# A change to a kernel

A Trainium2 kernel in raw Bass. Each change is traced through the code before it is run; then its result is given, and at the end why.

## The reference

~~~python
import math
import jax, jax.numpy as jnp
from jax import lax
import numpy as np
D_MODEL = 1024
BATCH = 1
SEQ = 512
DEPTH = 1
CHUNK = 64
MIX_WIDTH = D_MODEL
HG_WIDTH = MIX_WIDTH // 2
CONV_WIDTH = MIX_WIDTH - HG_WIDTH
HG_EXPAND = 128
HG_HEADS = HG_WIDTH // HG_EXPAND
HG_DK = HG_EXPAND
HG_DV = HG_WIDTH // HG_HEADS
CONV_K = 3
N_MEM = 256
XA_HEADS = 4
XA_HEAD_DIM = D_MODEL // XA_HEADS
D_FF = ((8 * D_MODEL // 3 + 255) // 256) * 256
IN_COLS = 4 * HG_WIDTH + 3 * CONV_WIDTH
EPS = 1e-6
kernel_name = "hymba_hgrn2_shortconv_macaron_block"
def rmsnorm(x, g):
    xf = x.astype(jnp.float32)
    y = xf * lax.rsqrt(jnp.mean(xf * xf, axis=-1, keepdims=True) + EPS)
    return (y * g.astype(jnp.float32)).astype(x.dtype)
def swiglu(h, w_gu, w_down):
    gate, up = jnp.split(h @ w_gu, 2, axis=-1)
    return (jax.nn.silu(gate) * up) @ w_down
def hgrn2_chunkwise(q, log_f, k, v):
    B, T, H, DK = q.shape
    DV = v.shape[-1]
    n = T // CHUNK
    def to_chunks(a):
        return a.astype(jnp.float32).reshape(B, n, CHUNK, H, a.shape[-1]).transpose(1, 0, 3, 2, 4)
    qc, lfc, kc, vc = to_chunks(q), to_chunks(log_f), to_chunks(k), to_chunks(v)
    causal = jnp.tril(jnp.ones((CHUNK, CHUNK), dtype=bool))
    def step(S, inp):
        qb, lfb, kb, vb = inp
        b = jnp.cumsum(lfb, axis=2)
        diff = b[:, :, :, None, :] - b[:, :, None, :, :]
        decay = jnp.exp(jnp.where(causal[None, None, :, :, None], diff, -jnp.inf))
        attn = jnp.einsum('bhtk,bhtsk,bhsk->bhts', qb, decay, kb)
        o = attn @ vb + jnp.einsum('bhtk,bhkv->bhtv', qb * jnp.exp(b), S)
        b_last = b[:, :, -1:, :]
        S_new = jnp.exp(b_last[:, :, 0, :])[..., None] * S + jnp.einsum(
            'bhsk,bhsv->bhkv', kb * jnp.exp(b_last - b), vb)
        return S_new, o
    S0 = jnp.zeros((B, H, DK, DV), jnp.float32)
    _, o = lax.scan(step, S0, (qc, lfc, kc, vc))
    return o.transpose(1, 0, 3, 2, 4).reshape(B, T, H, DV)
def causal_dwconv(u, w):
    C = u.shape[-1]
    return lax.conv_general_dilated(
        u, w.astype(u.dtype)[:, None, :], window_strides=(1,), padding=[(CONV_K - 1, 0)],
        dimension_numbers=('NWC', 'WIO', 'NWC'), feature_group_count=C)
def token_mixing(h, w_in, lb, hg_norm, conv_w, conv_norm, w_out):
    B, T, _ = h.shape
    p = h @ w_in
    q, fz, i, g, gb, gc, u = jnp.split(
        p, np.cumsum([HG_WIDTH] * 4 + [CONV_WIDTH] * 2).tolist(), axis=-1)
    lbf = lb.astype(jnp.float32)
    f = lbf + (1.0 - lbf) * jax.nn.sigmoid(fz.astype(jnp.float32))
    log_f = jnp.log(f)
    k = 1.0 - f
    shp = (B, T, HG_HEADS, HG_DK)
    o_hg = hgrn2_chunkwise(jax.nn.silu(q).reshape(shp), log_f.reshape(shp),
                           k.reshape(shp), i.reshape(B, T, HG_HEADS, HG_DV))
    o_hg = rmsnorm(o_hg.astype(h.dtype), hg_norm).reshape(B, T, HG_WIDTH) * jax.nn.silu(g)
    o_cv = rmsnorm(gb * causal_dwconv(gc * u, conv_w), conv_norm)
    return jnp.concatenate([o_hg, o_cv], axis=-1) @ w_out
def cross_attention(h, m, wq, wkv, wo):
    B, T, _ = h.shape
    M = m.shape[1]
    q = (h @ wq).reshape(B, T, XA_HEADS, XA_HEAD_DIM)
    k, v = jnp.split(m @ wkv, 2, axis=-1)
    k = k.reshape(B, M, XA_HEADS, XA_HEAD_DIM)
    v = v.reshape(B, M, XA_HEADS, XA_HEAD_DIM)
    s = jnp.einsum('bthd,bmhd->bhtm', q, k).astype(jnp.float32) * (1.0 / math.sqrt(XA_HEAD_DIM))
    pr = jax.nn.softmax(s, axis=-1).astype(v.dtype)
    o = jnp.einsum('bhtm,bmhd->bthd', pr, v).reshape(B, T, D_MODEL)
    return o @ wo
def setup_inputs(seed: int = 0) -> dict:
    key = jax.random.key(seed)
    ks = iter(jax.random.split(key, 32))
    def nrm(shape, scale):
        return jax.random.normal(next(ks), shape, jnp.float32) * scale
    def gain(shape):
        return 1.0 + nrm(shape, 0.02)
    L = DEPTH
    return {
        "x": nrm((BATCH, SEQ, D_MODEL), 1.0),
        "mem": nrm((BATCH, N_MEM, D_MODEL), 1.0),
        "ffn1_norm": gain((L, D_MODEL)),
        "ffn1_w_gu": nrm((L, D_MODEL, 2 * D_FF), D_MODEL ** -0.5),
        "ffn1_w_down": nrm((L, D_FF, D_MODEL), D_FF ** -0.5),
        "mix_norm": gain((L, D_MODEL)),
        "w_in": nrm((L, D_MODEL, IN_COLS), D_MODEL ** -0.5),
        "lb_logits": nrm((DEPTH + 1, HG_WIDTH), 0.5),
        "hg_norm": gain((L, HG_DV)),
        "conv_w": nrm((L, CONV_K, CONV_WIDTH), CONV_K ** -0.5),
        "conv_norm": gain((L, CONV_WIDTH)),
        "w_out": nrm((L, MIX_WIDTH, D_MODEL), MIX_WIDTH ** -0.5),
        "xa_norm": gain((L, D_MODEL)),
        "mem_norm": gain((L, D_MODEL)),
        "xa_wq": nrm((L, D_MODEL, D_MODEL), D_MODEL ** -0.5),
        "xa_wkv": nrm((L, D_MODEL, 2 * D_MODEL), D_MODEL ** -0.5),
        "xa_wo": nrm((L, D_MODEL, D_MODEL), D_MODEL ** -0.5),
        "ffn2_norm": gain((L, D_MODEL)),
        "ffn2_w_gu": nrm((L, D_MODEL, 2 * D_FF), D_MODEL ** -0.5),
        "ffn2_w_down": nrm((L, D_FF, D_MODEL), D_FF ** -0.5),
        "final_norm": gain((D_MODEL,)),
    }
def reference(x, mem, ffn1_norm, ffn1_w_gu, ffn1_w_down, mix_norm, w_in, lb_logits,
              hg_norm, conv_w, conv_norm, w_out, xa_norm, mem_norm, xa_wq, xa_wkv, xa_wo,
              ffn2_norm, ffn2_w_gu, ffn2_w_down, final_norm):
    lower_bounds = jnp.cumsum(jax.nn.softmax(lb_logits.astype(jnp.float32), axis=0), axis=0)
    for l in range(DEPTH):
        x = x + 0.5 * swiglu(rmsnorm(x, ffn1_norm[l]), ffn1_w_gu[l], ffn1_w_down[l])
        x = x + token_mixing(rmsnorm(x, mix_norm[l]), w_in[l], lower_bounds[l],
                             hg_norm[l], conv_w[l], conv_norm[l], w_out[l])
        x = x + cross_attention(rmsnorm(x, xa_norm[l]), rmsnorm(mem, mem_norm[l]),
                                xa_wq[l], xa_wkv[l], xa_wo[l])
        x = x + 0.5 * swiglu(rmsnorm(x, ffn2_norm[l]), ffn2_w_gu[l], ffn2_w_down[l])
    return rmsnorm(x, final_norm)
_drawn_inputs = setup_inputs
def setup_inputs(seed=0):
    import zlib
    import numpy as np
    out = dict(_drawn_inputs(seed))
    spreads = {}
    factors = {'ffn1_norm': 5.079,
     'lb_logits': 3.118,
     'hg_norm': 8.0,
     'conv_norm': 4.782,
     'xa_norm': 8.0,
     'mem_norm': 8.0,
     'ffn2_norm': 8.0,
     'final_norm': 2.952}
    for name, (base, spread) in spreads.items():
        noise = np.random.default_rng([zlib.crc32(name.encode()), seed]).standard_normal(out[name].shape)
        drawn = base * np.exp(spread * noise) if base else spread * noise
        out[name] = __import__('jax').numpy.asarray(drawn.astype(out[name].dtype))
    for name, factor in factors.items():
        out[name] = (out[name] * factor).astype(out[name].dtype)
    return out
~~~

## The kernel

This version passes the check below. Parts that the changes do not touch are left out, as marked.

~~~python
import concourse.bass as bass
from concourse import mybir
from contextlib import ExitStack
D = 1024
T = 512
KC = D // 128
FF = 2816
FC = FF // 128
HEADS = 4
CC = 4
M = 256
XH = 4
CHUNK = 128
NCH = T // CHUNK
TT = T // 128
EPS = 1e-6
HALVES = [slice(0, T // 2), slice(T // 2, T)]
SLOTS = 4
UNIT = 1024
# ... lines 20 to 26 stand in the diff
U_DOWN1 = U_FFN1 + N_UP
U_MIX = U_DOWN1 + N_DOWN
MIX_SLOTS = [("f", 0), ("q", 0), ("v", 0), ("v", 1), ("v", 2), ("v", 3),
# ... lines 30 to 52 left out
Q = T // 2
# ... lines 54 to 67 left out
def block_kernel(nc, w_all, x_t, mem_t, params, consts_mask, ident_d, out):
# ... lines 69 to 74 left out
    MULT, ADD, SUB = ALU.mult, ALU.add, ALU.subtract
    ctx = ExitStack()
    with ctx:
        def sb(name, shape, dt=f32, where=ctx):
            return where.enter_context(nc.sbuf_tensor(name, shape, dt))
        def sem(name):
            return ctx.enter_context(nc.semaphore(name))
# ... lines 82 to 87 left out
        rstd = sb("rstd", [128, T])
        acc = sb("acc", [128, T])
# ... lines 90 to 96 stand in the diff
        masks = sb("masks", [128, MASK_COLS], u8)
# ... lines 98 to 110 stand in the diff
            return ap.rearrange("p (k t) -> p k t", k=4)
        t_h = [by_k(tiles(zr, 2 * o, 2)) for o in range(4)]
# ... lines 113 to 121 left out
                return tiles(zr, j), tiles(zr, HID + j)
            return tiles(zr, NF + 2 * (j - NF)), tiles(zr, NF + 2 * (j - NF) + 1)
# ... lines 124 to 147 stand in the diff
        mh = sb("mh", [128, KC, M], f32r, kv_mem)
        ml = sb("ml", [128, KC, M], f32r, kv_mem)
# ... lines 150 to 165 left out
        score_bank = [ctx.enter_context(nc.psum_tensor(f"score{i}", [128, 512], f32)) for i in range(2)]
        o_bank = ctx.enter_context(nc.psum_tensor("o_bank", [128, 512], f32))
        n_bank = ctx.enter_context(nc.psum_tensor("n_bank", [128, 512], f32))
# ... lines 169 to 171 left out
        p1 = [rstd[:, 0:Q], rstd[:, Q:T]]
# ... lines 173 to 177 left out
        piece_hi = sem("piece_hi")
        piece_lo = sem("piece_lo")
# ... lines 180 to 185 stand in the diff
        x_gain = sem("x_gain")
        out_new = sem("out_new")
# ... lines 188 to 193 left out
        group_read = sem("group_read")
# ... lines 195 to 206 left out
        consts_ready = sem("consts_ready")
# ... lines 208 to 211 left out
        k_ready = sem("k_ready")
        act_out = sem("act_out")
        silu_done = sem("silu_done")
        lf_ready = sem("lf_ready")
        diff_ready = sem("diff_ready")
        exp_ready = sem("exp_ready")
        score_in = sem("score_in")
        score_done = sem("score_done")
        score_read = sem("score_read")
        kd_ready = sem("kd_ready")
        qd_ready = sem("qd_ready")
        kdT_ready = sem("kdT_ready")
        S_ready = sem("S_ready")
        o_done = sem("o_done")
# ... lines 226 to 273 left out
        DIFFS = len(LEVELS) + 1
        EXPS = DIFFS + 1
        FN = {s_: i for i, s_ in enumerate([s_ for s_ in MIX_SLOTS if s_[0] in "qfg"])}
# ... lines 277 to 281 left out
        for kind, i in MIX_SLOTS:
# ... lines 283 to 312 left out
        def x_slot(a):
            return 2 if a == 6 else a % 2
        def score_no(h, a):
            return NL * h + a
        block = ctx.enter_context(nc.Block())
        @block.sync
        def _(sp):
            sp.dma_start(par[:, :], params).then_inc(par_loaded, 16)
            for k in range(KC):
                sp.dma_start(x[:, k, :], x_t[k, :, :]).then_inc(x_loaded[k], 16)
                if k + 1 >= 2 and k + 1 < KC:
# ... lines 324 to 331 stand in the diff
                    for c in range(SLOTS):
                        sp.wait_ge(lo_ready, i * SLOTS + (c - SLOTS + 1))
                        sp.dma_start(raw[:, c, :], w_all[bass.ds(i * SLOTS + c, 1), :, :].rearrange("a p n -> p (a n)"))\
                          .then_inc(raw_loaded[c], 16)
            def pairs(u0, which):
                for j in range(ST[which]):
                    u, p = u0 + 2 * (PRE[which] + j), j % 2
                    if j < 2:
                        sp.wait_ge(lo_ready, u - 2)
                    else:
                        sp.wait_ge(sums_made, ST[0] * which + j - 1)
                        sp.wait_ge(a22_lo, ST[0] * which + j - 1)
                    sp.dma_start(raw[:, 2 * p + 1, :].rearrange("p (a n) -> p a n", a=2),
                                 w_all[u:u + 2, :, 0:T].rearrange("a p n -> p a n")).then_inc(raw_loaded[2 * p + 1], 16)
                    sp.dma_start(raw[:, 2 * p, :], w_all[u, :, :]).then_inc(raw_loaded[2 * p], 16)
                    sp.dma_start(a22[p], w_all[u + 1, :, T:2 * T]).then_inc(a22_loaded[p], 16)
                for c in range(SLOTS):
                    if c % 2 == 0:
                        sp.wait_ge(sums_made, ST[0] * which + ST[which] - 1 + c // 2)
                    sp.dma_start(raw[:, c, :], w_all[u0 + P_UNIT + c, :, :]).then_inc(raw_loaded[c], 16)
# ... lines 352 to 363 left out
        def _(pool):
            def lo(slot):
                for k in range(0, KC, 2):
                    two = slice(128 * k, 128 * k + 256)
                    ins = nc.gpsimd.tensor_tensor(wl[:, slot, two], raw[:, slot, two], wh[:, slot, two].bitcast(f32), SUB)
# ... lines 369 to 388 left out
        def _(act):
# ... lines 390 to 423 left out
            def link(ins):
                own[0] += 1
                ins.then_inc(act_step, 1)
                act.wait_ge(act_step, own[0])
# ... lines 428 to 588 left out
            for k in range(KC):
                ks = slice(128 * k, 128 * k + 128)
                if k > 0:
                    act.wait_ge(piece_loaded[k], 16)
                    ins = nc.scalar.activation(wh[:, :, ks], raw[:, :, ks], ACT.Copy)
                    if k < KC - 1:
                        ins.then_inc(piece_hi, 1)
                    else:
                        ins.then_inc(hi_ready, SLOTS)
                act.wait_ge(x_loaded[k], 16)
                nc.scalar.activation(xh[:, k, :], x[:, k, :], ACT.Copy, scale=pcol("ffn1", k)).then_inc(x_hi, 1)
# ... lines 600 to 602 left out
            act.wait_ge(consts_ready, 3)
            act.wait_ge(lb_diff, 1)
            nc.scalar.activation(lbs[:, 1:3, :], lbs[:, 1:3, :], ACT.Exp).then_inc(lb_exp, 1)
            ffn("ffn1", 0)
# ... lines 607 to 629 stand in the diff
                if kind == "N":
                    inverse_root(("N", h), osq[:, :], n_bank[:, :], 128)
                    act.wait_ge(cat_new, h + 1)
                    nc.scalar.activation(cat_h[:, h, :], onrm, ACT.Copy).then_inc(cat_hi, 1)
            for at, (kind, c) in enumerate(MIX_SLOTS):
                if at == 0:
                    inverse_root("mix", rstd[:, :], n_bank[:, :], D)
# ... lines 637 to 649 stand in the diff
                if at == len(MIX_SLOTS) - 2:
# ... lines 651 to 655 left out
            inverse_root("conv", osq[:, :], n_bank[:, :], 128 * CC)
# ... lines 657 to 678 left out
            for kind, i in XA_ORDER + [("T", 3), ("O", 3)]:
# ... lines 680 to 691 left out
                if kind == "S":
# ... lines 693 to 695 left out
                    for t in range(TT):
                        nc.scalar.activation(P[:, t, :], score_bank[t // 2][:, (t % 2) * M:(t % 2 + 1) * M], ACT.Exp,
                                             bias=smax[:, t:t + 1], scale=1.0 / 16, accum_out=ssum[:, t:t + 1])\
# ... lines 699 to 713 left out
            for h, bk in enumerate((n_bank, o_bank)):
# ... lines 715 to 718 left out
                nc.scalar.activation(rstd[:, HALVES[h]], rstd[:, HALVES[h]], ACT.Exp, scale=-0.5).then_inc(rms_ready, 1)
        @block.vector
        def _(dve):
            steps = [0]
            def link(ins):
                steps[0] += 1
                ins.then_inc(dve_step, 1)
                dve.wait_ge(dve_step, steps[0])
# ... lines 727 to 733 stand in the diff
            V_.memset(cols[:, :], 0.0).then_inc(c21_read, 2)
# ... lines 735 to 739 left out
            link(V_.tensor_tensor(lbs[:, 0, :], l0, l1, ALU.max))
            V_.tensor_tensor(lbs[:, 1, :], l0, lbs[:, 0, :], SUB)
            V_.tensor_tensor(lbs[:, 2, :], l1, lbs[:, 0, :], SUB).then_inc(lb_diff, 1)
# ... lines 743 to 775 left out
            def ffn(norm, which):
# ... lines 777 to 804 left out
                def t_make(o):
                    if o == 0:
                        dve.wait_ge(xn_new, KC * which + KC)
                        ins = V_.tensor_tensor(t_f[0], B11, B12, SUB)
                    elif o == 1:
                        dve.wait_ge(t_new, 4 * which + 1)
                        ins = V_.scalar_tensor_tensor(out=t_f[1], in0=t_f[0], scalar=-1.0, in1=B22, op0=MULT, op1=SUB)
                    elif o == 2:
                        ins = V_.tensor_tensor(t_f[2], B22, B12, SUB)
# ... lines 814 to 991 left out
            for k in range(KC):
# ... lines 993 to 999 left out
                ins = V_.tensor_tensor(wl[:, :, ks], raw[:, :, ks], wh[:, :, ks].bitcast(f32), SUB)
                if k < KC - 1:
                    ins.then_inc(piece_lo, 1)
                else:
                    ins.then_inc(lo_ready, SLOTS)
                dve.wait_ge(x_hi, k + 1)
                V_.scalar_tensor_tensor(out=xl[:, k, :], in0=x[:, k, :], scalar=pcol("ffn1", k),
                                        in1=xh[:, k, :].bitcast(f32), op0=MULT, op1=SUB).then_inc(x_lo, 1)
# ... lines 1008 to 1012 left out
            link(V_.tensor_tensor(lbs[:, 3, :], lbs[:, 1, :], lbs[:, 2, :], ADD))
# ... lines 1014 to 1069 stand in the diff
                if kind == "L":
                    if a == 0:
                        dve.wait_ge(k_ready, h + 1)
                        dve.wait_ge(silu_done, SN["q", h] + 1)
# ... lines 1074 to 1081 left out
                    factors(h, 2 * a)
                    factors(h, 2 * a + 1)
# ... lines 1084 to 1102 stand in the diff
                if kind == "S":
                    dve.wait_ge(n_done, N["S", h] + 1)
                    for c in range(NCH - 1):
                        u = n_bank[:, 128 * c:128 * c + 128]
                        if c == 0:
# ... lines 1108 to 1114 stand in the diff
                if kind == "N":
                    dve.wait_ge(rms_ready, R["N", h] + 1)
                    V_.tensor_tensor(onrm, o_bank[:, :], osq[:, :], MULT).then_inc(o_read, 1)
                    dve.wait_ge(o_read, h + 1)
                    dve.wait_ge(silu_done, SN["g", h] + 1)
                    V_.scalar_tensor_tensor(out=onrm, in0=onrm, scalar=pcol("hgn", 0),
                                            in1=gb[:, h % 2, :], op0=MULT, op1=MULT).then_inc(cat_new, 1)
                    dve.wait_ge(cat_hi, h + 1)
                    V_.tensor_tensor(cat_l[:, h, :], onrm, cat_h[:, h, :].bitcast(f32), SUB)\
                        .then_inc(cat_lo, 1)
            for at, (kind, c) in enumerate(MIX_SLOTS):
# ... lines 1126 to 1152 stand in the diff
                elif c == 3:
                    dve.wait_ge(unit_used, U_MIX + at + 1)
                    for t in range(TT):
                        V_.tensor_scalar(V[:, t, :], bank[(G_V + t) % 4][:, :], cols[:, t:t + 1], None, MULT)\
                            .then_inc(group_read, 1)
                for st in STEPS[at]:
# ... lines 1159 to 1173 stand in the diff
            dve.wait_ge(rms_ready, R["conv"] + 1)
            for c in range(CC + 1):
# ... lines 1176 to 1178 left out
                if c > 0:
                    dve.wait_ge(cat_hi, HEADS + c)
                    V_.tensor_tensor(cat_l[:, HEADS + c - 1, :], convO[:, c - 1, :],
                                     cat_h[:, HEADS + c - 1, :].bitcast(f32), SUB).then_inc(cat_lo, 1)
            clear()
            V_.memset(rstd[:, M:2 * M], 0.0).then_inc(msq_added, 1)
            for k in range(KC):
                dve.wait_ge(msq_ready, k + 1)
                dve.wait_ge(msq_added, k + 1)
                V_.tensor_tensor(rstd[:, M:2 * M], rstd[:, M:2 * M], msq[:, k % 2, :], ADD).then_inc(msq_added, 1)
            for m in range(KC):
# ... lines 1190 to 1192 left out
                for k in range(2 * (m - 2), 2 * (m - 1)) if 2 <= m < 6 else ():
                    V_.scalar_tensor_tensor(out=memf[:, k, :], in0=memf[:, k, :], scalar=pcol("mem", k),
                                            in1=rstd[:, 0:M], op0=MULT, op1=MULT).then_inc(mem_norm, 1)
# ... lines 1196 to 1204 left out
            for kind, i in XA_ORDER + [("T", 3), ("O", 3)]:
# ... lines 1206 to 1213 left out
                if kind == "vx":
                    for t in range(2):
                        cs = slice(512 * i, 512 * i + 512)
# ... lines 1217 to 1265 left out
        def _(pe):
# ... lines 1267 to 1456 left out
            pe.wait_ge(consts_ready, 1)
            for _ in range(10):
                nc.tensor.matmul(n_bank[:, 0:128], ones[:, :], ones[:, :], start=True, stop=True)
            ffn(0, "ffn1", Q_X0)
            def step(kind, h, a):
                if kind in ("L", "K", "Q"):
# ... lines 1463 to 1482 stand in the diff
                    if h == 0:
                        pe.wait_ge(ident_loaded, 16)
# ... lines 1485 to 1491 stand in the diff
                    pe.wait_ge(group_read, G_V + TT + 4)
                    n_wait(("S", h))
                    for c in range(NCH - 1):
                        last = nc.tensor.matmul(n_bank[:, 128 * c:128 * c + 128], kdT[:, c, :],
                                                V[:, c, 128 * h:128 * h + 128], start=True, stop=True)
# ... lines 1497 to 1503 stand in the diff
                        ts = slice(128 * t, 128 * t + 128)
                        nc.tensor.matmul(o_bank[:, ts], V[:, t, 128 * h:128 * h + 128], attn[:, t, :],
                                         start=(t == 0), stop=False, skip_group_check=True)
# ... lines 1507 to 1513 stand in the diff
                    pe.wait_ge(osq_ready, h + 1)
                    n_wait(("N", h))
                    nc.tensor.matmul(n_bank[:, :], ones[:, :], osq[:, :], start=True, stop=True).then_inc(n_done, 1)
            for at, (kind, c) in enumerate(MIX_SLOTS):
                u = U_MIX + at
                if kind == "v":
                    pe.wait_ge(lo_ready, u + 1)
                    for t in range(TT):
# ... lines 1522 to 1524 left out
                        for kk in range(2):
                            k = 2 * c + kk
                            ts = slice(128 * t, 128 * t + 128)
# ... lines 1528 to 1590 left out
            def xa_step(kind, i):
                if kind == "q":
                    group(XU["q", i], XG["q", i], x_phase=2 if i == 0 else None)
                if kind == "vx":
                    for k2 in range(4):
                        u = XU["vx", i] + k2
                        pe.wait_ge(lo_ready, u + 1)
                        for t in range(2):
# ... lines 1599 to 1601 left out
                            for kk in range(2):
                                k = 2 * k2 + kk
                                ts = slice(128 * t, 128 * t + 128)
# ... lines 1605 to 1607 left out
                if kind == "S":
# ... lines 1609 to 1613 left out
                    for t in range(TT):
                        ts = slice(128 * t, 128 * t + 128)
# ... lines 1616 to 1641 left out
            together(U_WO, G_WO, {0: xa_steps(("T", 2), ("S", 3)), 1: xa_steps(("O", 2)),
                                  2: xa_steps(("T", 3)), 3: xa_steps(("O", 3))}, KC)
# ... lines 1644 to 1647 left out
def _pack_weights(w):
# ... lines 1649 to 1666 left out
    first = {"q": 0, "f": 4, "g": 12, "B": 16, "C": 20, "u": 24}
    for at, (kind, c) in enumerate(MIX_SLOTS):
# ... lines 1669 to 1677 left out
    for half in range(2):
        for k2 in range(4):
            units[XU["vx", half] + k2] = k_major(
                w["xa_wkv"][0][256 * k2:256 * k2 + 256, D + 512 * half:D + 512 * half + 512])
    return units
# ... lines 1683 to 1697 stand in the diff
    params = np.ascontiguousarray(np.concatenate([
        column(w["ffn1_norm"][0]), column(w["mix_norm"][0]), column(w["xa_norm"][0]), column(w["ffn2_norm"][0]),
        column(w["final_norm"]), column(w["mem_norm"][0]), column(w["hg_norm"][0]), column(w["conv_norm"][0]),
        column(w["conv_w"][0].reshape(-1)), column(w["lb_logits"].reshape(-1))], axis=1))
    arrays = {"w_all": _pack_weights(w), "x_t": x_t, "mem_t": mem_t, "params": params,
              "masks_d": _level_masks(), "ident_d": np.eye(128, dtype=np.float32)}
    nc = bacc.Bacc("TRN2", target_bir_lowering=False, num_devices=1)
    args = [nc.dram_tensor(n, a.shape, mybir.dt.from_np(a.dtype), kind="ExternalInput").ap() for n, a in arrays.items()]
    out = nc.dram_tensor("out_t", (KC, 128, T), mybir.dt.float32, kind="ExternalOutput").ap()
# ... lines 1707 to 1710 stand in the diff
~~~

## The check

Each version is built for the chip and then run in the instruction-level simulator with its race detector on. The run must end, and the outputs must be finite and agree with the reference within bounds. A version can fail by a data race, a semaphore race, a deadlock, NaN or inf, wrong values, a read of memory that it has not written, or a refusal by the build. The simulator fills memory that was never written with NaN and refuses most reads of bytes that still belong to an earlier tile.

## Change 1, to the kernel above

~~~diff
--- before.py
+++ after.py
@@ -20,7 +20,10 @@
 DOWN_SPLIT = [8, 8, 6]
 LEVELS = [64, 32, 16, 8, 4, 2, 1]
 NL = len(LEVELS) + 1
-MASK_COLS = 64 * len(LEVELS) + 128
+MASK_COLS = 128 * NL + 256
+PAIR = 258
+XW = T + 128
+CONV = 264
 U_FFN1 = 0
 N_UP = 2 * FC
 N_DOWN = KC * len(DOWN_SPLIT)
@@ -90,7 +93,7 @@
         sq = sb("sq", [128, 2, T])
         gbuf = sb("gbuf", [128, 2, T])
         ubuf = sb("ubuf", [128, 2, T])
-        convV, lf = ubuf[:, 0, :], ubuf[:, 1, :]
+        convV, convC = ubuf[:, 0, :], ubuf[:, 1, :]
         half_tanh = gbuf[:, 0, :]
         ones = sb("ones", [128, 128])
         ident = sb("ident", [128, 128])
@@ -98,13 +101,15 @@
         par = sb("par", [128, NPAR])
         lbs = sb("lbs", [128, 8, HEADS])
         few = sb("few", [128, 2])
-        eps, one = few[:, 0:1], few[:, 1:2]
+        eps, half = few[:, 0:1], few[:, 1:2]
         cols = sb("cols", [128, TT])
         ffn_mem = ExitStack()
         zf = sb("zf", [128, TILES * T], f32, ffn_mem)
         ffn_mem.close()
         zr = sb("zr", [128, TILES * T], f32r, ffn_mem)
         ffn_mem.close()
+        def by_chunk(ap):
+            return ap.rearrange("p (g c t) -> p g c t", g=2, c=2)
         def tiles(z, first, n=1):
             return z[:, first * T:(first + n) * T]
         def by_k(ap):
@@ -124,24 +129,52 @@
         cat_h = sb("cat_h", [128, KC, T], f32r)
         cat_l = sb("cat_l", [128, KC, T], f32r)
         mix_mem = ExitStack()
-        qb = sb("qb", [128, 2, T], f32, mix_mem)
-        fb = sb("fb", [128, 2, T], f32, mix_mem)
+        qf = sb("qf", [128, 2, 2 * T], f32, mix_mem)
         gb = sb("gb", [128, 2, T], f32, mix_mem)
         V = sb("V", [128, TT, 512], f32, mix_mem)
-        b = sb("b", [128, T], f32, mix_mem)
-        restart = sb("restart", [128, T], f32, mix_mem)
-        X = sb("X", [128, 3, T], f32, mix_mem)
+        b = sb("b", [128, 2 * PAIR], f32, mix_mem)
+        lf = sb("lf", [128, 2 * PAIR], f32, mix_mem)
+        restart = sb("restart", [128, 2 * PAIR], f32, mix_mem)
+        X = sb("X", [128, 3 * XW + 256], f32, mix_mem)
         attn = sb("attn", [128, TT, 128], f32, mix_mem)
-        eb = sb("eb", [128, T], f32, mix_mem)
-        kd = sb("kd", [128, T], f32, mix_mem)
+        both = sb("both", [128, 2, TT, 128], f32, mix_mem)
+        tri = sb("tri", [128, 2, 128], f32, mix_mem)
         kdT = sb("kdT", [128, TT, 128], f32, mix_mem)
         S = sb("S", [128, NCH - 1, 128], f32, mix_mem)
         osq = sb("osq", [128, T], f32, mix_mem)
         onrm = sb("onrm", [128, T], f32, mix_mem)[:, :]
-        convC = sb("convC", [128, T], f32, mix_mem)
-        convU = sb("convU", [128, 2 + T], f32, mix_mem)
+        convU = sb("convU", [128, 2, CONV], f32, mix_mem)
         convO = sb("convO", [128, CC, T], f32, mix_mem)
         mix_mem.close()
+        def four(h):
+            return qf[:, h % 2, :].rearrange("p (g s t) -> p g s t", g=2, s=4)
+        def q_of(h):
+            return four(h)[:, :, 0:4:3, :]
+        def f_of(h):
+            return four(h)[:, :, 1:3, :]
+        def in_pairs(t_):
+            return t_[:, :].rearrange("p (g w) -> p g w", g=2)
+        kd = both[:, :, 0:TT:2, :]
+        eb = both[:, :, 1:TT:2, :]
+        kd_eb = both[:, :, 0:TT:3, :]
+        eb_kd = both[:, :, 1:3, :]
+        lf_in = in_pairs(lf)[:, :, 1:257].rearrange("p g (c t) -> p g c t", c=2)
+        b_in = b[:, :].rearrange("p (g c w) -> p g c w", g=2, c=2)[:, :, :, 0:128]
+        conv_in = convU[:, :, :].rearrange("p g (c w) -> p g c w", c=2)[:, :, :, 0:128]
+        def half_of(a, s):
+            at_, m = XW * x_slot(a) + 128 * s, LEVELS[a]
+            return X[:, at_:at_ + T].rearrange("p (i n s m) -> p i n s m", i=NCH, s=2, m=m)[:, :, :, s, :]
+        def level_of(a):
+            return X[:, XW * x_slot(a):XW * x_slot(a) + XW]
+        def keys_of(a, g):
+            at_ = XW * x_slot(a) + 256 * g + 128
+            return X[:, at_:at_ + 128]
+        def queries_of(a, g):
+            at_, m = XW * x_slot(a) + 256 * g, LEVELS[a]
+            halves = X[:, at_:at_ + 2 * (256 + m)].rearrange("p (s w) -> p s w", s=2)[:, :, 0:128]
+            return halves.rearrange("p s (n z m) -> p n s z m", z=2, m=m)[:, :, :, 0, :]
+        def chunk_of(view, c):
+            return view[:, c // 2, c % 2, :]
         xa_mem = ExitStack()
         kv_mem = ExitStack()
         memf = sb("memf", [128, KC, M], f32, kv_mem)
@@ -180,6 +213,7 @@
         x_loaded = [sem(f"x_loaded{i}") for i in range(KC)]
         par_loaded = sem("par_loaded")
         mask_loaded = sem("mask_loaded")
+        attn_ready = sem("attn_ready")
         ident_loaded = sem("ident_loaded")
         mem_loaded = sem("mem_loaded")
         out_stored = sem("out_stored")
@@ -324,8 +358,7 @@
                     sp.dma_start(raw[:, :, 128 * k + 128:128 * k + 256],
                                  w_all[0:SLOTS, :, 128 * k + 128:128 * k + 256].rearrange("u p n -> p u n"))\
                       .then_inc(piece_loaded[k + 1], 16)
-            sp.dma_start(gbuf[:, :, :].rearrange("p a t -> p (a t)")[:, 0:MASK_COLS], consts_mask)\
-              .then_inc(mask_loaded, 16)
+            sp.dma_start(masks[:, :], consts_mask).then_inc(mask_loaded, 16)
             sp.dma_start(ident[:, :], ident_d).then_inc(ident_loaded, 16)
             def whole(first, last):
                 with sp.Fori(first // SLOTS, last // SLOTS) as i:
@@ -607,23 +640,23 @@
             def decays(h, a):
                 for l in range(2 * a, 2 * a + 2 if a < 2 else len(LEVELS)):
                     act.wait_ge(diff_ready, DIFFS * h + l + 1)
-                    nc.scalar.activation(X[:, x_slot(l), :], X[:, x_slot(l), :], ACT.Exp).then_inc(exp_ready, 1)
+                    nc.scalar.activation(level_of(l), level_of(l), ACT.Exp).then_inc(exp_ready, 1)
             def step(kind, h, a):
-                f = fb[:, h % 2, :]
+                f = f_of(h)
                 if kind == "A":
                     act.preload_act_table_set("natural_log_exp_and_others")
                     act.wait_ge(lb_ready, 1)
                     link(nc.scalar.activation(f, f, ACT.Identity, bias=lbs[:, 5, h:h + 1], scale=lbs[:, 6, h:h + 1]))
-                    nc.scalar.activation(lf, f, ACT.Ln).then_inc(lf_ready, 1)
-                    nc.scalar.activation(f, f, ACT.Identity, bias=one, scale=-1.0).then_inc(k_ready, 1)
+                    nc.scalar.activation(lf_in, f, ACT.Ln).then_inc(lf_ready, 1)
+                    nc.scalar.activation(f, f, ACT.Identity, bias=half, scale=-0.5).then_inc(k_ready, 1)
                     if h == 0:
                         decays(h, 0)
                 if kind == "L" and (h, a) != (0, 0):
                     decays(h, a)
                 if kind == "K":
                     act.wait_ge(diff_ready, DIFFS * (h + 1))
-                    nc.scalar.activation(kd[:, :], kd[:, :], ACT.Exp).then_inc(exp_ready, 1)
-                    nc.scalar.activation(eb[:, :], b[:, :], ACT.Exp).then_inc(exp_ready, 1)
+                    nc.scalar.activation(eb_kd, eb_kd, ACT.Exp).then_inc(exp_ready, 1)
+                    nc.scalar.activation(kd_eb, b_in, ACT.Exp).then_inc(exp_ready, 1)
                 if kind == "O":
                     act.wait_ge(o_done, h + 1)
                     nc.scalar.activation(osq[:, :], o_bank[:, :], ACT.Square).then_inc(osq_ready, 1)
@@ -637,13 +670,14 @@
                 if at == 1:
                     inverse_root("mixcol", cols[:, :], n_bank[:, 0:TT], D)
                 if kind in "qfg":
-                    buf = {"q": qb, "f": fb, "g": gb}[kind]
+                    buf = {"q": q_of, "f": f_of, "g": lambda h: gb[:, h % 2, :]}[kind](c)
                     act.wait_ge(group_read, SLOT_GROUP[at] + 5)
                     if kind == "f":
-                        nc.scalar.activation(buf[:, c % 2, :], buf[:, c % 2, :], ACT.Sigmoid).then_inc(act_out, 1)
+                        nc.scalar.activation(buf, buf, ACT.Sigmoid).then_inc(act_out, 1)
                         act.wait_ge(act_out, FN[kind, c] + 1)
                     else:
-                        nc.scalar.activation(half_tanh, buf[:, c % 2, :], ACT.Tanh).then_inc(act_out, 1)
+                        th = half_tanh if kind == "g" else by_chunk(half_tanh)
+                        nc.scalar.activation(th, buf, ACT.Tanh, scale=1.0 if kind == "g" else 0.5).then_inc(act_out, 1)
                 ahead(U_MIX + at)
                 for st in STEPS[at]:
                     step(*st)
@@ -727,7 +761,7 @@
                 return ins
             V_ = nc.vector
             V_.memset(ones[:, :], 1.0).then_inc(consts_ready, 1)
-            V_.memset(one, 1.0).then_inc(consts_ready, 1)
+            V_.memset(half, 0.5).then_inc(consts_ready, 1)
             V_.memset(eps, EPS).then_inc(consts_ready, 1)
             link(V_.memset(acc[:, :], 0.0))
             V_.memset(rstd[:, :], 0.0).then_inc(group_read, 4)
@@ -1014,56 +1048,56 @@
             link(V_.reciprocal(lbs[:, 4, :], lbs[:, 3, :]))
             link(V_.tensor_tensor(lbs[:, 5, :], lbs[:, 1, :], lbs[:, 4, :], MULT))
             V_.tensor_scalar(lbs[:, 6, :], lbs[:, 5, :], -1.0, 1.0, MULT, ADD).then_inc(lb_ready, 1)
-            dve.wait_ge(mask_loaded, 16)
-            link(V_.tensor_copy(masks[:, :], gbuf[:, :, :].rearrange("p a t -> p (a t)")[:, 0:MASK_COLS]))
             ffn("ffn1", 0)
             link(V_.memset(restart[:, :], 1.0))
-            V_.memset(restart[:, :].rearrange("p (c t) -> p c t", t=CHUNK)[:, :, 0:1], 0.0)
+            V_.memset(in_pairs(restart)[:, :, 0:258:129], 0.0)
+            V_.memset(in_pairs(lf)[:, :, 0:258:257], 0.0)
+            V_.memset(X[:, :], 0.0)
             V_.memset(attn[:, :, :], 0.0)
-            link(V_.memset(convU[:, 0:2], 0.0))
+            dve.wait_ge(mask_loaded, 16)
+            link(V_.memset(convU[:, 0, 128:130], 0.0))
             norm_of("mix")
-            def blocks(t_, m):
-                return t_.rearrange("p (n s m) -> p n s m", s=2, m=m)
             def differences(h, a):
                 m = LEVELS[a]
-                nb = T // (2 * m)
                 if a == 6 or a < 2:
                     if h:
                         dve.wait_ge(score_done, score_no(h - 1, 6 if a == 6 else 4 + a) + 1)
                 else:
                     dve.wait_ge(score_done, score_no(h, a - 2) + 1)
-                bb, xx = blocks(b[:, :], m), blocks(X[:, x_slot(a), :], m)
-                mid = bb[:, :, 0, m - 1:m].to_broadcast([128, nb, m])
-                V_.tensor_tensor(xx[:, :, 1, :], bb[:, :, 1, :], mid, SUB)
-                V_.tensor_tensor(xx[:, :, 0, :], mid, bb[:, :, 0, :], SUB).then_inc(diff_ready, 1)
+                bb = b[:, :].rearrange("p (i w) -> p i w", i=NCH)[:, :, 0:128].rearrange("p i (n s m) -> p i n s m", s=2, m=m)
+                mid = bb[:, :, :, 1, 0:1].to_broadcast([128, NCH, 64 // m, m])
+                V_.tensor_tensor(half_of(a, 1), bb[:, :, :, 1, :], mid, SUB)
+                V_.tensor_tensor(half_of(a, 0), mid, bb[:, :, :, 0, :], SUB).then_inc(diff_ready, 1)
             def factors(h, a):
                 m = LEVELS[a]
-                xx, qq, kk = (blocks(t_, m) for t_ in (X[:, x_slot(a), :], qb[:, h % 2, :], fb[:, h % 2, :]))
+                qk = qf[:, h % 2, :].rearrange("p (i z n s m) -> p i z n s m", i=NCH, z=2, s=2, m=m)
                 dve.wait_ge(exp_ready, EXPS * h + a + 1)
-                V_.tensor_tensor(xx[:, :, 1, :], xx[:, :, 1, :], qq[:, :, 1, :], MULT)
-                V_.tensor_tensor(xx[:, :, 0, :], xx[:, :, 0, :], kk[:, :, 0, :], MULT).then_inc(score_in, 1)
+                V_.tensor_tensor(half_of(a, 1), half_of(a, 1), qk[:, :, 1, :, 1, :], MULT)
+                V_.tensor_tensor(half_of(a, 0), half_of(a, 0), qk[:, :, 0, :, 0, :], MULT).then_inc(score_in, 1)
             def take_scores(h, a):
                 s = score_no(h, a)
                 dve.wait_ge(score_done, s + 1)
                 if s > 0:
                     dve.wait_ge(score_read, s)
-                if a == 0 and h > 0:
-                    dve.wait_ge(o_done, h)
-                mk = masks[:, 64 * a:64 * a + (64 if a < len(LEVELS) else 128)]
                 if a < len(LEVELS):
-                    m = LEVELS[a]
-                    at_ = attn[:, :, :].rearrange("p t (n s m) -> p t n s m", s=2, m=m)[:, :, :, 1, :]
-                    mk = mk.rearrange("p (a n m) -> p a n m", a=1, m=m).to_broadcast([128, TT, 64 // m, m])
-                    sc = score_bank[s % 2][:, 0:T // 2].rearrange("p (t n m) -> p t n m", t=TT, m=m)
+                    mk = masks[:, 128 * a:128 * a + 128].rearrange("p (a n) -> p a n", a=1).to_broadcast([128, 2, 128])
+                    sc = score_bank[s % 2][:, 0:256].rearrange("p (g n) -> p g n", g=2)
+                    V_.copy_predicated(tri[:, :, :], mk, sc).then_inc(score_read, 1)
                 else:
-                    at_ = attn[:, :, :]
-                    mk = mk.rearrange("p (a n) -> p a n", a=1).to_broadcast([128, TT, 128])
+                    if h > 0:
+                        dve.wait_ge(o_done, h)
+                    mk = masks[:, 128 * a:128 * a + 128].rearrange("p (a n) -> p a n", a=1).to_broadcast([128, TT, 128])
                     sc = score_bank[s % 2][:, :].rearrange("p (t s) -> p t s", t=TT)
-                V_.copy_predicated(at_, mk, sc).then_inc(score_read, 1)
+                    V_.copy_predicated(attn[:, :, :], mk, sc).then_inc(score_read, 1)
+                    dve.wait_ge(score_read, s + 1)
+                    mk = masks[:, 128 * NL:].rearrange("p (a c n) -> p a c n", a=1, c=2).to_broadcast([128, 2, 2, 128])
+                    both_ways = tri[:, :, :].rearrange("p g (c n) -> p g c n", c=1).to_broadcast([128, 2, 2, 128])
+                    V_.copy_predicated(attn[:, :, :].rearrange("p (g c) n -> p g c n", g=2), mk, both_ways)\
+                        .then_inc(attn_ready, 1)
             def step(kind, h, a):
                 if kind == "A":
                     dve.wait_ge(lf_ready, h + 1)
-                    link(V_.tensor_tensor_scan(b[:, :], restart[:, :], lf, 0.0, MULT, ADD))
+                    link(V_.tensor_tensor_scan(b[:, :], restart[:, :], lf[:, :], 0.0, MULT, ADD))
                     if h == 0:
                         differences(h, 0)
                         differences(h, 1)
@@ -1084,19 +1118,17 @@
                     if a == 2:
                         factors(h, 6)
                 if kind == "K":
-                    b3 = b[:, :].rearrange("p (c t) -> p c t", t=CHUNK)
-                    last = b3[:, :, CHUNK - 1:CHUNK].to_broadcast([128, NCH, CHUNK])
-                    V_.tensor_tensor(kd[:, :].rearrange("p (c t) -> p c t", t=CHUNK), last, b3, SUB)\
-                        .then_inc(diff_ready, 1)
+                    b3 = in_pairs(b)
+                    last = b3[:, :, 128:257:128].rearrange("p g (c t) -> p g c t", t=1).to_broadcast([128, 2, 2, 128])
+                    V_.tensor_tensor(eb_kd, last, b_in, SUB).then_inc(diff_ready, 1)
                     take_scores(h, 4)
                     take_scores(h, 5)
-                    dve.wait_ge(exp_ready, EXPS * h + DIFFS)
-                    V_.tensor_tensor(kd[:, :], kd[:, :], fb[:, h % 2, :], MULT).then_inc(kd_ready, 1)
+                    dve.wait_ge(exp_ready, EXPS * (h + 1))
+                    V_.tensor_tensor(kd, kd, f_of(h), MULT).then_inc(kd_ready, 1)
                 if kind == "Q":
                     take_scores(h, 6)
                     take_scores(h, 7)
-                    dve.wait_ge(exp_ready, EXPS * (h + 1))
-                    V_.tensor_tensor(qb[:, h % 2, :], qb[:, h % 2, :], eb[:, :], MULT).then_inc(qd_ready, 1)
+                    V_.tensor_tensor(q_of(h), q_of(h), eb, MULT).then_inc(qd_ready, 1)
                     dve.wait_ge(n_done, N["Q", h] + 1)
                     V_.tensor_copy(kdT[:, :, :], n_bank[:, :].rearrange("p (t k) -> p t k", t=TT))\
                         .then_inc(kdT_ready, 1)
@@ -1108,7 +1140,8 @@
                             ins = V_.tensor_copy(S[:, 0, :], u)
                         else:
                             ins = V_.scalar_tensor_tensor(out=S[:, c, :], in0=S[:, c - 1, :],
-                                                          scalar=eb[:, CHUNK * (c + 1) - 1:CHUNK * (c + 1)],
+                                                          scalar=chunk_of(eb, c)[:, CHUNK - 1:CHUNK] if c % 2
+                                                          else chunk_of(eb, c)[:, 0:1],
                                                           in1=u, op0=MULT, op1=ADD)
                         ins.then_inc(S_ready, 1)
                         dve.wait_ge(S_ready, (NCH - 1) * h + c + 1)
@@ -1126,27 +1159,33 @@
                 g = SLOT_GROUP[at]
                 src = bank[g % 4][:, :]
                 if kind in "qfg":
-                    dst = {"q": qb, "f": fb, "g": gb}[kind][:, c % 2, :]
+                    dst = {"q": q_of, "f": f_of, "g": lambda h: gb[:, h % 2, :]}[kind](c)
                     dve.wait_ge(unit_used, U_MIX + at + 1)
                     if kind == "q" and c >= 2:
                         dve.wait_ge(o_done, c - 1)
-                    if kind == "f":
-                        V_.tensor_tensor(dst, src, rstd[:, :], MULT).then_inc(group_read, 1)
-                    else:
+                    if kind == "g":
                         V_.scalar_tensor_tensor(out=dst, in0=src, scalar=0.5, in1=rstd[:, :], op0=MULT, op1=MULT)\
                             .then_inc(group_read, 1)
                         dve.wait_ge(act_out, FN[kind, c] + 1)
                         V_.scalar_tensor_tensor(out=dst, in0=half_tanh, scalar=1.0, in1=dst, op0=ADD, op1=MULT)\
                             .then_inc(silu_done, 1)
+                    else:
+                        V_.tensor_tensor(dst, by_chunk(src), by_chunk(rstd[:, :]), MULT).then_inc(group_read, 1)
+                    if kind == "q":
+                        dve.wait_ge(act_out, FN[kind, c] + 1)
+                        for g in range(2):
+                            last = V_.scalar_tensor_tensor(out=dst[:, g], in0=by_chunk(half_tanh)[:, g], scalar=1.0,
+                                                           in1=dst[:, g], op0=ADD, op1=MULT)
+                        last.then_inc(silu_done, 1)
                 elif kind == "B":
                     dve.wait_ge(unit_used, U_MIX + at + 1)
                     V_.tensor_tensor(convO[:, c, :], src, convV, MULT).then_inc(group_read, 1)
                 elif kind == "C":
                     dve.wait_ge(unit_used, U_MIX + at + 1)
-                    V_.tensor_tensor(convC[:, :], src, rstd[:, :], MULT).then_inc(group_read, 1)
+                    V_.tensor_tensor(convC, src, rstd[:, :], MULT).then_inc(group_read, 1)
                 elif kind == "u":
                     dve.wait_ge(unit_used, U_MIX + at + 1)
-                    V_.tensor_tensor(convU[:, 2:], src, convC[:, :], MULT).then_inc(group_read, 1)
+                    V_.tensor_tensor(conv_in, by_chunk(src), by_chunk(convC), MULT).then_inc(group_read, 1)
                 elif c == 0:
                     dve.wait_ge(rms_ready, R["mixcol"] + 1)
                     clear()
@@ -1159,15 +1198,20 @@
                     step(*st)
                 if kind == "C":
                     dve.wait_ge(group_read, g + 5)
-                    link(V_.tensor_tensor(convC[:, :], convC[:, :], rstd[:, :], MULT))
+                    link(V_.tensor_tensor(convC, convC, rstd[:, :], MULT))
                 if kind == "u":
                     dve.wait_ge(group_read, g + 5)
                     w = [pcol("convw", CC * k + c) for k in range(3)]
-                    link(V_.tensor_scalar(convV, convU[:, 2:], w[2], None, MULT))
-                    link(V_.scalar_tensor_tensor(out=convV, in0=convU[:, 1:1 + T], scalar=w[1],
-                                                 in1=convV, op0=MULT, op1=ADD))
-                    link(V_.scalar_tensor_tensor(out=convV, in0=convU[:, 0:T], scalar=w[0],
-                                                 in1=convV, op0=MULT, op1=ADD))
+                    V_.tensor_copy(convU[:, :, 130:131], convU[:, :, 1:2])
+                    V_.tensor_copy(convU[:, :, 131:132], convU[:, :, 0:1])
+                    V_.tensor_copy(convU[:, 1, 128:129], convU[:, 0, 259:260])
+                    V_.tensor_copy(convU[:, 1, 129:130], convU[:, 0, 258:259])
+                    link(V_.tensor_scalar(by_chunk(convV), conv_in, w[2], None, MULT))
+                    for k in (1, 2):
+                        for c_, at_ in enumerate((k, 132 - k)):
+                            ins = V_.scalar_tensor_tensor(out=by_chunk(convV)[:, :, c_], in0=convU[:, :, at_:at_ + 128],
+                                                          scalar=w[2 - k], in1=by_chunk(convV)[:, :, c_], op0=MULT, op1=ADD)
+                        link(ins)
                     link(V_.tensor_tensor(convV, convV, rstd[:, :], MULT))
                 if kind == "B":
                     add_squares(Q_CONV + c)
@@ -1463,20 +1507,19 @@
                     first = {"L": 2 * a - 2, "K": 4, "Q": 6}[kind]
                     for l in range(first, min(first + 2, NL)) if first >= 0 else ():
                         s = score_no(h, l)
+                        sc = score_bank[s % 2]
                         if l < len(LEVELS):
                             pe.wait_ge(score_in, len(LEVELS) * h + l + 1)
-                            lhs = X[:, x_slot(l), :]
-                            rhs = lhs.rearrange("p (t n s m) -> p t n s m", t=TT, s=2, m=LEVELS[l])[:, :, :, 1, :]
-                            width = 64
-                        else:
-                            lhs = fb[:, h % 2, :]
-                            rhs = qb[:, h % 2, :].rearrange("p (t s) -> p t s", t=TT)
-                            width = 128
                         if s >= 2:
                             pe.wait_ge(score_read, s - 1)
-                        for t in range(TT):
-                            last = nc.tensor.matmul(score_bank[s % 2][:, width * t:width * (t + 1)],
-                                                    lhs[:, 128 * t:128 * t + 128], rhs[:, t], start=True, stop=True)
+                        if l < len(LEVELS):
+                            for g in range(2):
+                                last = nc.tensor.matmul(sc[:, 128 * g:128 * g + 128], keys_of(l, g), queries_of(l, g),
+                                                        start=True, stop=True)
+                        else:
+                            for t in range(TT):
+                                last = nc.tensor.matmul(sc[:, 128 * t:128 * t + 128], chunk_of(f_of(h), t),
+                                                        chunk_of(q_of(h), t), start=True, stop=True)
                         last.then_inc(score_done, 1)
                 if kind == "Q":
                     pe.wait_ge(kd_ready, h + 1)
@@ -1485,7 +1528,7 @@
                     n_wait(("Q", h))
                     for t in range(TT):
                         ts = slice(128 * t, 128 * t + 128)
-                        last = nc.tensor.transpose(n_bank[:, ts], kd[:, ts], ident[:, :])
+                        last = nc.tensor.transpose(n_bank[:, ts], chunk_of(kd, t), ident[:, :])
                     last.then_inc(n_done, 1)
                 if kind == "S":
                     pe.wait_ge(kdT_ready, h + 1)
@@ -1497,7 +1540,7 @@
                     last.then_inc(n_done, 1)
                 if kind == "O":
                     pe.wait_ge(S_ready, (NCH - 1) * (h + 1))
-                    pe.wait_ge(score_read, NL * (h + 1))
+                    pe.wait_ge(attn_ready, h + 1)
                     if h > 0:
                         pe.wait_ge(o_read, h)
                     for t in range(TT):
@@ -1507,7 +1550,7 @@
                     pe.wait_ge(qd_ready, h + 1)
                     for c in range(1, NCH):
                         cs = slice(CHUNK * c, CHUNK * c + CHUNK)
-                        last = nc.tensor.matmul(o_bank[:, cs], S[:, c - 1, :], qb[:, h % 2, cs],
+                        last = nc.tensor.matmul(o_bank[:, cs], S[:, c - 1, :], chunk_of(q_of(h), c),
                                                 start=False, stop=(c == NCH - 1), skip_group_check=True)
                     last.then_inc(o_done, 1)
                 if kind == "N":
@@ -1683,15 +1726,19 @@
 def _level_masks():
     import numpy as np
     s, t = np.arange(128)[:, None], np.arange(128)[None, :]
-    masks = [(s // (2 * m) == t // (2 * m)) & (s % (2 * m) < m) & (t % (2 * m) >= m) for m in LEVELS]
-    masks = [mask[:, np.arange(128) % (2 * m) >= m] for mask, m in zip(masks, LEVELS)]
-    return np.concatenate(masks + [s == t], 1).astype(np.float32)
+    masks = [(s // (2 * m) == t // (2 * m)) & (s // m != t // m) for m in LEVELS]
+    return np.concatenate(masks + [s == t, s > t, s < t], 1).astype(np.uint8)
+def _mirrored():
+    import numpy as np
+    t = np.arange(T).reshape(NCH, CHUNK)
+    t[0::2] = t[0::2, ::-1]
+    return t.reshape(T)
 def kernel(**inputs):
     import numpy as np
     import concourse.bacc as bacc
     from concourse.bass_utils import run_bass_kernel_spmd
     w = {n: np.asarray(a) for n, a in inputs.items()}
-    x_t = np.ascontiguousarray(w["x"][0].T).reshape(KC, 128, T)
+    x_t = np.ascontiguousarray(w["x"][0].T[:, _mirrored()]).reshape(KC, 128, T)
     mem_t = np.ascontiguousarray(w["mem"][0].T.reshape(KC, 128, M).transpose(1, 0, 2))
     def column(v):
         return v.reshape(-1, 128).T
@@ -1707,4 +1754,4 @@
     block_kernel(nc, *args, out)
     r = run_bass_kernel_spmd(nc, [arrays], core_ids=[0])
     got = r.results[0]["out_t"]
-    return np.ascontiguousarray(got.reshape(D, T).T)[None]
+    return np.ascontiguousarray(got.reshape(D, T)[:, _mirrored()].T)[None]
~~~

### Trace

1. Hunks in order.
 - Constants: `MASK_COLS = 128 * NL + 256` = 1280, `PAIR` 258, `XW` 640, `CONV` 264.
 - `convC` moves to `ubuf[:, 1, :]`. `lf` becomes its own buffer. `one` becomes `half`.
 - `mix_mem`: `qf`, wider `b`, `lf`, `restart`, `X` (2176 columns), `both`, `tri`, `convU`, and views over them.
 - New semaphore `attn_ready`. The mask DMA goes straight into `masks`.
 - ACT: `level_of` exps, k scaled by 0.5, exps on `eb_kd` and `kd_eb`, q tanh with scale 0.5.
 - DVE: memsets, differences, factors, score taking into `tri` and then `attn`, K/Q/S steps, conv.
 - PE: score matmuls per pair, the transpose, the `attn_ready` wait, `chunk_of` operands.
 - Host: u8 masks, and `_mirrored` on input and output.

2. Mirroring. `t[0::2] = t[0::2, ::-1]` reverses chunks 0 and 2 and is its own inverse, so applying it on input and output cancels. In an even chunk, position p holds time 127-p.

3. Scan. `lf` in a pair is 0, chunk even at 1..128, chunk odd at 129..256, 0. `restart` is zero at 0 and 129.
 - For the even chunk, `b_in` takes columns 0..127, so b'[p] is the sum over times after t.
 - For the odd chunk it takes 129..256, the inclusive sum.
 - `last` takes columns 128 and 256, both totals.
 - `eb_kd` = slots 1,2: for c=0, total-b' is the true b (eb); for c=1, total-b is kd. `kd_eb` = slots 0,3 is exp(b') = kd and exp(b) = eb. `kd` = 0,2 and `eb` = 1,3 agree.
 - The S scalar takes eb at position 0 for even c, where b'=0 gives exp(total), and position 127 for odd c. Correct.

4. Factor of two. q is x(1+tanh(x/2)) = 2 silu, and k is 0.5(1-f). Scores, the product of S with q and the diagonal each hold one q and one k, so the factor cancels.

5. Level layout. `half_of(a, s)` starts at 640·slot+128s.
 - Region 0 holds chunk 0's s=0 blocks, which are queries.
 - Region 1 holds chunk 0's s=1 and chunk 1's s=0, which are keys.
 - Region 2 holds queries of chunks 1 and 2, region 3 holds keys, and region 4 holds chunk 3's s=1.
 - `qf` order is q0 f0 f1 q1, so z=1 with s=1 is f for even chunks and q for odd ones; this agrees.
 - `queries_of` ends at 1280+256+640 = 2176, the width of `X`.
 - Its order is n, s, m, which is the natural column position, so the mask (same 2m block, other half) fits. `tri` then has s>t for chunk 2g and s<t for chunk 2g+1, and the last two mask blocks split them. `attn`'s unused triangle stays at its memset zero.

6. `tri` is never memset; is an unwritten cell used? The seven levels cover every s≠t. The diagonal is left, and the masks s>t and s<t are both false there, so the selection drops it. `attn`'s diagonal comes from level 7.

7. Orders. The `o_done` wait at a=0 is gone, but `attn` is now written only at level 7, after `dve.wait_ge(o_done, h)`. The second write to `attn` waits `score_read` s+1, and PE waits `attn_ready, h + 1`, one increment per head. The next head's write of `tri` follows the read on the same VectorE queue, and between them stand VectorE's waits in step S on `S_ready`, which its own later instructions raise. `both`: ACT writes it after `diff_ready`, which DVE raises after waiting on the transposes of the earlier head. `exp_ready` is 9 per head, and the kd product waits for 9(h+1). These close.

8. Conv. Even chunk at 0..127 with pads 128,129 = times -1,-2: zero for g=0, from columns 259 and 258 for g=1. Odd chunk at 132..259 with 131 from column 0 and 130 from column 1. Taps at k and 132-k with w[2-k] match the causal kernel. The four copies complete before the link on `tensor_scalar`, so the taps read written bytes.

9. Masks. The host gives uint8 and `masks` is u8; `dve.wait_ge(mask_loaded, 16)` stands before the first use. The known growth of `mix_mem` is +922 floats, or 3688 bytes, plus 704 for masks; the total depends on lines left out.

10. `nc.scalar.activation(level_of(l), level_of(l), ACT.Exp)` covers all 640 columns. Are all of them rewritten before each exp? Differences write 512 of them: region 0 only in s=0 blocks, region 4 only in s=1 blocks. The other 128 keep what they had: zero from `V_.memset(X[:, :], 0.0)` at first, afterwards the last level's leftovers.

11. Follow one gap cell. Slot 0 serves levels 0, 2 and 4 (m = 64, 16, 4). Region 0 position 84 = 64+16+4 lies in the s=1 half for all three, so no difference or factor ever writes it. Head 0 gives exp(0)=1, then 2.718, then 15.15. Head 1 gives 3.8e6 at level 0, and at level 2 exp(3.8e6), which is inf in fp32. Slot 1 does the same with 32+8+2 = 42. Slot 2 has one exp per head, 3.8e6 after four, finite. Other gap cells hold q products, already grown by an exp, and may overflow sooner.

12. Does the inf reach a product? `queries_of` takes only z=0 blocks: s=0 in region 0, and s=1 in region 4 through the shift by m. `keys_of` takes regions 1 and 3, fully rewritten. Factors read only their own halves. So the inf stays in gap cells and no output depends on it; but the ACT instruction writes inf, and later ones read it.

13. Weighing. The algebra, masks, waits and conv close. What remains is an inf written to SBUF on every schedule from head 1, level 2 at the latest. It does not spread, so the outputs themselves should be right; the check, however, names inf on the way as a failure, and a simulator that tests instruction results for finiteness would stop at that Exp. If inf in unused cells is tolerated, the version passes, the riskiest access then being the `queries_of` view, closed by the 2176-column width. The forecast is non-finite values on the way.

Verdict before the run: it produces NaN or inf (chance of passing: 40 in 100).

### Result

The version produced NaN or inf.

~~~text
NonfiniteError: dt.float32@X_set:[[2176, 128], [1, 640]]_acted has 7 nonfinite elements, 0.008544921875%
~~~

## Trying a fix

Steps 10 and 11 found it: the message's 640-column access on `X`, 2176 wide, is `level_of(l)`, and 7 of 128 x 640 cells overflow. Exp must cover just the two written halves. Step 6's unwritten `tri` diagonal, also read, needs a zero.

~~~diff
--- before.py
+++ after.py
@@ -165,6 +165,4 @@
             at_, m = XW * x_slot(a) + 128 * s, LEVELS[a]
             return X[:, at_:at_ + T].rearrange("p (i n s m) -> p i n s m", i=NCH, s=2, m=m)[:, :, :, s, :]
-        def level_of(a):
-            return X[:, XW * x_slot(a):XW * x_slot(a) + XW]
         def keys_of(a, g):
             at_ = XW * x_slot(a) + 256 * g + 128
@@ -641,5 +639,6 @@
                 for l in range(2 * a, 2 * a + 2 if a < 2 else len(LEVELS)):
                     act.wait_ge(diff_ready, DIFFS * h + l + 1)
-                    nc.scalar.activation(level_of(l), level_of(l), ACT.Exp).then_inc(exp_ready, 1)
+                    nc.scalar.activation(half_of(l, 1), half_of(l, 1), ACT.Exp)
+                    nc.scalar.activation(half_of(l, 0), half_of(l, 0), ACT.Exp).then_inc(exp_ready, 1)
             def step(kind, h, a):
                 f = f_of(h)
@@ -1054,4 +1053,5 @@
             V_.memset(in_pairs(lf)[:, :, 0:258:257], 0.0)
             V_.memset(X[:, :], 0.0)
+            V_.memset(tri[:, :, :], 0.0)
             V_.memset(attn[:, :, :], 0.0)
             dve.wait_ge(mask_loaded, 16)
~~~

Each Exp now reads only fresh differences, which are never positive, so leftovers are not raised again. The halves are disjoint, and one `exp_ready` per level stays, on the second of two ScalarE instructions in strict FIFO order. No buffer grows. The new risk is the first half's missing increment, should the race detector want one; a later fault in the score views or the convolution may also have been hidden. Passing is likelier than not. Chance of passing: 80 in 100.

The patched version passed the check.

The run confirms that Exp over the two written halves, with `tri` zeroed, passes; the patched version was not run on a chip. The hunks were not run apart, so the need for the `tri` memset is unproven. The fault is cured with no added wait and the rest of the change kept; each level takes a second ScalarE instruction. `V_.memset(X[:, :], 0.0)` now fills gap cells that no printed line reads.

## Why change 1 failed

The deciding rule comes from the check: an inf that a ScalarE activation gives fails, whether or not an output depends on it. Before the change a slot of `X` held exactly T columns, and the two subtractions of a level rewrote all of them before its Exp, so nothing was exponentiated twice.

The trace's worked cell is likely not the one that stopped the run. In the first region alone 16 columns of slot 0 lie in gaps at every level, so that route would give at least 2048 infs at once. The small count suggests leftover query products: v, then exp(v), then exp(exp(v)), infinite once v exceeds about 4.5, which head 0 can reach.

By the printed code only the checker objects: `queries_of`, `keys_of` and `factors` never touch a gap cell, so the inf would not reach the outputs on a chip (not run).

The trace in hindsight. Steps 10 and 11 decided it. One figure in step 5 is false: slot 2 serves only level 6, where m is 1, so `queries_of` ends at 1280+256+514 = 2050 at most, not at 2176; that is still inside `X`, so the conclusion stands. Step 13 repeats the width as what closes the view. The worked cell, position 84, only bounds when the first inf must appear; the small count favours step 11's brief remark that other gap cells "may overflow sooner". The result settles step 13's doubt: inf in unused cells is not tolerated. Step 6 closed the unwritten diagonal of `tri` by noting that both masks are false there; no run tests that, since the patched version zeroes `tri`. Step 9's total rests on left-out lines.

To carry over. When a buffer gains padding so that blocks can be addressed by shifted views, compare the cells that each in-place instruction, here Exp, covers with those rewritten before it; cells that it covers but nothing has rewritten can compound from level to level, and this check stops at inf even where no output uses it.
